# A change to a kernel

A Trainium2 kernel in raw Bass. Each change is traced through the code before it is run; then its result is given, and at the end why.

## The inputs

From the reference program:

~~~python
D_MODEL = 1024
BATCH = 1
SEQ = 1024
DEPTH = 1
DEC_BATCH = 8
DEC_SEQ = 8
PAST_LEN = 1024
PAGE_SIZE = 128
C_CONV = D_MODEL // 2
HEAD_DIM = 64
N_HEADS = D_MODEL // (2 * HEAD_DIM)
N_KV_HEADS = N_HEADS // 2
GROUP = N_HEADS // N_KV_HEADS
N_IDX_HEADS = 16
IDX_DIM = 64
TOPK_MAX = 256
Q_BLOCK = 128
CONV_WIDTH = 31
ROPE_THETA = 500000.0
ROPE_FRACTION = 4
D_MIX = C_CONV + N_HEADS * HEAD_DIM
D_FF = -(-(8 * D_MODEL) // (3 * 256)) * 256
IN_SPLIT_SIZES = (C_CONV, C_CONV, N_HEADS * HEAD_DIM, N_KV_HEADS * HEAD_DIM,
                  N_KV_HEADS * HEAD_DIM, N_IDX_HEADS * IDX_DIM, IDX_DIM)
D_IN = sum(IN_SPLIT_SIZES) + N_IDX_HEADS
kernel_name = 'hymba_conformer_dsa_decoder_step'
_drawn_inputs = setup_inputs
def setup_inputs(seed: int = 0) -> dict:
    key = jax.random.key(seed)
    ks = jax.random.split(key, 24)
    f32 = jnp.float32
    n_pages = PAST_LEN // PAGE_SIZE
    n_used = DEC_BATCH * n_pages
    n_pool = n_used + n_used // 4
    def nrm(k, shape, scale=1.0):
        return jax.random.normal(k, shape, f32) * scale
    page_table = jax.random.permutation(ks[0], n_pool)[:n_used].reshape(DEC_BATCH, n_pages).astype(jnp.int32)
    return {
        'x_prompt': nrm(ks[1], (BATCH, SEQ, D_MODEL)),
        'x_sample': nrm(ks[2], (DEC_BATCH, DEC_SEQ, D_MODEL)),
        'cache_k': nrm(ks[3], (DEPTH, n_pool, PAGE_SIZE, N_KV_HEADS, HEAD_DIM)),
        'cache_v': nrm(ks[4], (DEPTH, n_pool, PAGE_SIZE, N_KV_HEADS, HEAD_DIM)),
        'cache_idx_k': nrm(ks[5], (DEPTH, n_pool, PAGE_SIZE, IDX_DIM)),
        'state_conv': nrm(ks[6], (DEPTH, DEC_BATCH, CONV_WIDTH - 1, C_CONV), 0.5),
        'page_table': page_table,
        'attn_norm_g': 1.0 + nrm(ks[7], (DEPTH, D_MODEL), 0.1),
        'w_in': nrm(ks[8], (DEPTH, D_MODEL, D_IN), D_MODEL ** -0.5),
        'q_norm_g': 1.0 + nrm(ks[9], (DEPTH, HEAD_DIM), 0.1),
        'k_norm_g': 1.0 + nrm(ks[10], (DEPTH, HEAD_DIM), 0.1),
        'conv_dw_w': nrm(ks[11], (DEPTH, CONV_WIDTH, C_CONV), CONV_WIDTH ** -0.5),
        'conv_dw_b': nrm(ks[12], (DEPTH, C_CONV), 0.01),
        'conv_ln_g': 1.0 + nrm(ks[13], (DEPTH, C_CONV), 0.1),
        'conv_ln_b': nrm(ks[14], (DEPTH, C_CONV), 0.01),
        'w_out': nrm(ks[15], (DEPTH, D_MIX, D_MODEL), D_MIX ** -0.5),
        'ffn_norm_g': 1.0 + nrm(ks[16], (DEPTH, D_MODEL), 0.1),
        'w_gate': nrm(ks[17], (DEPTH, D_MODEL, D_FF), D_MODEL ** -0.5),
        'w_up': nrm(ks[18], (DEPTH, D_MODEL, D_FF), D_MODEL ** -0.5),
        'w_down': nrm(ks[19], (DEPTH, D_FF, D_MODEL), D_FF ** -0.5),
    }
def setup_inputs(seed=0):
    import zlib
    import numpy as np
    out = dict(_drawn_inputs(seed))
    spreads = {}
    factors = {'q_norm_g': 5.734, 'conv_dw_b': 6.399, 'conv_ln_b': 8.0}
    for name, (base, spread) in spreads.items():
        noise = np.random.default_rng([zlib.crc32(name.encode()), seed]).standard_normal(out[name].shape)
        drawn = base * np.exp(spread * noise) if base else spread * noise
        out[name] = __import__('jax').numpy.asarray(drawn.astype(out[name].dtype))
    for name, factor in factors.items():
        out[name] = (out[name] * factor).astype(out[name].dtype)
    return out
~~~

## The kernel

This version passes the check below. Parts that the changes do not touch are left out, as marked.

~~~python
from contextlib import ExitStack
import numpy as np
import concourse.bass as bass
from concourse import mybir
F32 = mybir.dt.float32
F32R = mybir.dt.float32r
BF16 = mybir.dt.bfloat16
I32 = mybir.dt.int32
ALU = mybir.AluOpType
ACT = mybir.ActivationFunctionType
AX_X = mybir.AxisListType.X
P = 128
D = 1024
S = 1024
NS, TS = 8, 8
PAST, PAGE = 1024, 128
NPG = PAST // PAGE
C = 512
NH, NKV, HD = 8, 4, 64
# ... lines 20 to 23 left out
KT = D // P
CT = C // P
SR = NS * TS
ROWS = S + SR
NT = S // P + 1
SAMPLE = NT - 1
# ... lines 30 to 32 left out
U_VAL, U_GATE, Q_AT, KV_AT = 0, C, 2 * C, 2 * C + NH * HD
# ... lines 34 to 39 left out
RMS_EPS, LN_EPS = 1e-6, 1e-5
RAW, SLOTS = 2, 6
N_KIW, N_QI, N_KV, N_Q, N_U, N_OUT, N_FFN = 0, 1, 9, 13, 17, 25, 33
FG = F // P // 2
BLOCKS = [(0, 384), (384, 768), (768, ROWS)]
ALL = [SAMPLE] + list(range(S // P))
SEL = [SAMPLE] + list(range(FIRST, S // P))
CHUNKS = [ALL, SEL, SEL, ALL, ALL, ALL, ALL]
BASE = [sum(len(c) for c in CHUNKS[:i]) for i in range(8)]
# ... lines 49 to 54 stand in the diff
def cols_of(t):
    return slice(t * P, t * P + rows_of(t))
def acc_at(t):
    return sum((j + 1) * P for j in range(FIRST, t))
def dve_parts(n):
    return max(0, n + 1 - 4 * NH)
def mask_at(t):
    return sum((j + 1) * P for j in range(t))
K_ID, K_TRI, K_COS, K_SIN = 0, P, 2 * P, 2 * P + NT * 16
# ... lines 64 to 69 left out
K_CB = K_CW + CT * W
K_LG = K_CB + CT
K_LB = K_LG + CT
K_IOTA = K_LB + CT
K_FEW = K_IOTA + 8
K_END = K_FEW + NSEL + 1
def shape_constants():
    f = np.zeros((P, K_END), np.float32)
    f[:, K_ID:K_ID + P] = np.eye(P)
    after = np.arange(P)[None, :] > np.arange(P)[:, None]
# ... lines 80 to 84 left out
    pos[:SR, SAMPLE] = PAST + np.arange(SR) % TS
# ... lines 86 to 102 left out
def decoder_program(nc, A, O):
    ctx = ExitStack()
    with ctx:
# ... lines 106 to 109 left out
        hi_t = sb("hi_t", [P, KT, ROWS], F32R)
        lo_t = sb("lo_t", [P, KT, ROWS], F32R)
# ... lines 112 to 115 left out
        kf = sb("kf", [P, K_END])
# ... lines 117 to 126 left out
        ones = sb("ones", [P, P])
# ... lines 128 to 130 left out
        lnr = sb("lnr", [P, NT])
# ... lines 132 to 189 left out
        ysq = at_w("ysq", 38912, [P, CT, 384])
        lnd = at_w("lnd", 45056, [P, 3, P])
# ... lines 192 to 196 left out
        v_new = at("v_new", 0, [TS, NS, NKV * HD])
# ... lines 198 to 210 left out
        ps = ctx.enter_context(nc.psum_tensor("ps", [P, 8, 512], F32))
# ... lines 212 to 214 left out
        consts_made = sem("consts_made")
# ... lines 216 to 273 left out
        conv_done = sem("conv_done")
        mean_mm = sem("mean_mm")
        yc_ready = sem("yc_ready")
        ysq_ready = sem("ysq_ready")
        var_mm = sem("var_mm")
        lnv_ready = sem("lnv_ready")
        lnr_ready = sem("lnr_ready")
        lnd_ready = sem("lnd_ready")
        lnb_mm = sem("lnb_mm")
        yn_ready = sem("yn_ready")
        silu_done = sem("silu_done")
        mixc_hi = sem("mixc_hi")
        mixc_lo = sem("mixc_lo")
        q_in = [sem(f"q_in{i}") for i in range(2)]
        qt_ps = sem("qt_ps")
        qt_ready = sem("qt_ready")
        qk_done = sem("qk_done")
        sm_done = sem("sm_done")
# ... lines 292 to 298 left out
        ot_ps = sem("ot_ps")
        mixa_hi = sem("mixa_hi")
        mixa_lo = sem("mixa_lo")
        sk_in = [sem(f"sk_in{i}") for i in range(2)]
        sv_in = [sem(f"sv_in{i}") for i in range(2)]
        vn_in = sem("vn_in")
# ... lines 305 to 331 left out
        ident = kf[:, K_ID:K_ID + P]
# ... lines 333 to 342 left out
        def _(sp):
# ... lines 344 to 357 left out
            def load_unit(n):
# ... lines 359 to 363 left out
                elif N_U <= n < N_OUT:
# ... lines 365 to 368 left out
            def load_x(o):
# ... lines 370 to 372 left out
                src = A["x_sample"] if t == SAMPLE else A["x_prompt"][cols_of(t), :]
                sp.dma_start(xin[0:rows_of(t), o % 3, :], src).then_inc(x_in[o % 3], 16)
# ... lines 375 to 378 left out
            sp.dma_start(kf[:, :], A["kf"]).then_inc(consts_in, 16)
# ... lines 380 to 385 left out
            sp.dma_start(O["conv_sample"][:, 0:PU - TS, :], A["state"][:, TS:PU, :]).then_inc(cst_out, 16)
# ... lines 387 to 410 left out
            for i in range(NT):
                if i >= 2:
                    sp.wait_ge(qt_ps, i - 1)
                r = rows_of(i)
# ... lines 415 to 428 left out
                    pg = sp.value_load(pages[0:1, b * NPG + j:b * NPG + j + 1], min_val=0,
                                       max_val=ck.shape[0] - 1)
                    sp.dma_start(v_b[b % 2][:, j, :],
                                 A["cache_v"][bass.ds(pg, 1)].rearrange("o s c -> s (o c)")
                                 ).then_inc(sv_in[b % 2], 16)
# ... lines 434 to 446 stand in the diff
                load_unit(25 + b)
                load_unit(26 + b)
                load_values(b)
                load_values(b + 1)
            sp.wait_ge(mixs_lo, 1)
            sp.wait_ge(mixs_hi, 1)
            sp.dma_start(x1[:, 0:SAMPLE, :], A["x_prompt"].rearrange("(t p) d -> p t d", p=P)).then_inc(x1_in, 16)
            sp.dma_start(x1[0:SR, SAMPLE, :], A["x_sample"]).then_inc(x1_in, 16)
# ... lines 455 to 467 left out
            for o in range(NT):
                t = ALL[o]
                sp.wait_ge(y_added, 1 + 2 * NT * (FG - 1) + 2 * o + 2)
                dst = O["y_sample"] if t == SAMPLE else O["y_prompt"][cols_of(t), :]
                sp.dma_start(dst, x1[0:rows_of(t), t, :]).then_inc(stores, 16)
            sp.wait_ge(stores, 16 * (6 + NT))
        @block.gpsimd
        def _(pool):
            pool.memset(half_neg[:, :], -0.5).then_inc(pool_step, 1)
            pool.memset(w_all[:, :, :], 0.0).then_inc(consts_made, 1)
            pool.memset(ones[:, :], 1.0 / C).then_inc(consts_made, 1)
# ... lines 479 to 488 left out
            def split(n):
# ... lines 490 to 495 left out
                pool.tensor_tensor(w_lo[:, n % SLOTS, 0:w], w_raw[:, n % RAW, 0:w],
                                   w_hi[:, n % SLOTS, 0:w].bitcast(F32), ALU.subtract).then_inc(split_lo, 1)
            def row_rs(q, r, width_):
                pool.wait_ge(ms_ready, q + 1)
                pool.tensor_scalar(rs[0:r, q:q + 1], ms[0:r, q:q + 1], 1.0 / width_, RMS_EPS,
                                   ALU.mult, ALU.add).then_inc(pool_step, 1)
# ... lines 502 to 504 left out
            def key_inverses():
                pool.wait_ge(head_ms, 1)
                m = SAMPLE * NKV
                pool.tensor_tensor(hk[:, 1, 0:m], hk[:, 0, 0:m], half_neg[:, 0:m], ALU.pow)
                pool.tensor_tensor(hk[0:SR, 1, m:], hk[0:SR, 0, m:], half_neg[0:SR, 0:NKV], ALU.pow).then_inc(head_rs, 1)
            def query_inverses(o):
                r = rows_of(ALL[o])
# ... lines 512 to 514 left out
            for o in range(NT):
                row_rs(o, rows_of(ALL[o]), D)
# ... lines 517 to 527 left out
            for k in range(len(BLOCKS)):
                pool.wait_ge(lnv_ready, k + 1)
                pool.tensor_tensor(lnr[:, 3 * k:3 * k + 3], lnr[:, 3 * k:3 * k + 3], half_neg[:, 0:3],
                                   ALU.pow).then_inc(lnr_ready, 1)
            pool.wait_ge(mixc_lo, len(BLOCKS))
# ... lines 533 to 535 left out
            for o in range(NT):
                row_rs(NT + o, rows_of(ALL[o]), D)
            for j in range(6):
                split(N_FFN + j)
            with pool.Fori(0, FG - 1) as g:
                for j in range(6):
# ... lines 542 to 546 left out
                    elif j == 4:
# ... lines 548 to 553 left out
                    pool.tensor_tensor(w_lo[:, slot, :], w_raw[:, raw, :], w_hi[:, slot, :].bitcast(F32),
                                       ALU.subtract).then_inc(split_lo, 1)
        @block.tensor
        def _(pe):
# ... lines 558 to 618 left out
            pe.transpose(ps[0:NI, 5, SR:2 * SR], wi_tok[0:SR, SAMPLE, :], ident[0:SR, 0:SR]).then_inc(kit_ps, 1)
            pe.wait_ge(kit_ready, 6)
            pe.matmul(ps[:, 5, 0:SR], kf[0:NI, K_E:K_E + P], wts[:, :], start=True, stop=True).then_inc(wx_done, 1)
# ... lines 622 to 660 left out
            for b in range(NS):
# ... lines 662 to 665 left out
                for j, (a, z) in enumerate(KB):
# ... lines 667 to 677 left out
            for t in range(S // P):
                for p in range(2):
                    pe.transpose(ps[:, 2 * p + t // 4, (t % 4) * P:(t % 4 + 1) * P],
                                 k_tok[:, t, p * P:(p + 1) * P], ident)
            for p in range(2):
                mm = pe.transpose(ps[:, 4, p * SR:(p + 1) * SR], k_tok[0:SR, SAMPLE, p * P:(p + 1) * P],
                                  ident[0:SR, 0:SR])
            mm.then_inc(kt_ps, 1)
            pe.wait_ge(kt_ready, 3)
            for ct in range(CT):
                for g in range(2):
                    n = N_U + 2 * ct + g
                    pe.wait_ge(split_lo, n + 1)
                    for j, (a, z) in enumerate(BLOCKS):
# ... lines 692 to 696 left out
                        for k in range(KT):
                            w = unit(n, k, P)
                            mm = three(ps[:, s % 8, 0:z - a], *w, hi_t[:, k, a:z], lo_t[:, k, a:z],
# ... lines 700 to 704 left out
            for ct in range(CT):
                pe.transpose(ps[0:PU, 0, ct * P:(ct + 1) * P], u_last[:, ct, 0:PU], ident)
                mm = pe.transpose(ps[0:SR, 1, ct * P:(ct + 1) * P], u_last[:, ct, PU:], ident)
            mm.then_inc(ut_ps, 1)
            pe.wait_ge(cst_ready, 2)
            NA = NH * (S // P)
            def query_transposes(i):
                pe.wait_ge(q_in[i % 2], 16 * (i // 2 + 1))
                if i > 1:
                    pe.wait_ge(mixa_hi, i - 1)
                    pe.wait_ge(mixa_lo, i - 1)
                r = rows_of(i)
                for j in range(4):
                    mm = pe.transpose(ps[:, 7, j * P:j * P + r], q_ld[0:r, i % 2, j * P:(j + 1) * P], ident[0:r, 0:r])
# ... lines 719 to 722 left out
            def scores(n):
                i, h = divmod(n, NH)
                if h == 0:
                    pe.wait_ge(qt_ready, i + 1)
                if n >= 2:
                    pe.wait_ge(sm_done, n - 1)
                kh, pair, j = head(h)
                half = slice(kh * HD, (kh + 1) * HD)
# ... lines 731 to 736 left out
            def turn(n):
# ... lines 738 to 743 left out
                for s in range(i + 1):
                    mm = pe.transpose(ps[:, 4 + s // 4, (s % 4) * P:(s % 4 + 1) * P],
                                      sm[:, n % 4, s * P:(s + 1) * P], ident)
# ... lines 747 to 752 left out
                if h == 0 and i > 0:
                    pe.wait_ge(o_ready, i)
                for s in range(i + 1):
                    mm = pe.matmul(ps[:, 6, h * HD:(h + 1) * HD], pt[:, n % 2, s * P:(s + 1) * P],
                                   v_tok[:, s, (h // 2) * HD:(h // 2 + 1) * HD], start=(s == 0), stop=(s == i))
                mm.then_inc(pv_done, 1)
# ... lines 759 to 767 stand in the diff
                    scores(n)
                if n >= 2 and n - 2 < NA:
                    turn(n - 2)
                if n >= 3:
                    values(n - 3)
                if n % NH == 5 and n < NA:
# ... lines 774 to 805 stand in the diff
                    pe.wait_ge(sk_in[par], 16 * NPG * (pr + 1))
                    pe.wait_ge(ktn_ready, b + 1)
                    if par == 0:
                        pe.wait_ge(qblk_ready, 1)
                        if pr > 0:
                            pe.wait_ge(sexp_done, pr)
                    rows = slice(par * SR, (par + 1) * SR)
                    for j, (a, z) in enumerate(KB):
# ... lines 814 to 819 left out
            def turn_outputs(pr):
# ... lines 821 to 823 left out
                for p in range(2):
                    mm = pe.transpose(ps[:, 7, p * P:(p + 1) * P], o_s[:, p * P:(p + 1) * P], ident)
                mm.then_inc(sot_ps, 1)
            sample_scores(0)
            for pr in range(NS // 2):
# ... lines 829 to 831 left out
                for s in range(NPG + 1):
                    w = P if s < NPG else TS
                    mm = pe.transpose(ps[0:w, 3 + s // 4, (s % 4) * P:(s % 4 + 1) * P],
                                      p_s[:, s * P:s * P + w], ident)
# ... lines 836 to 839 left out
                pe.wait_ge(vn_in, 16)
                for par in range(2):
                    b = 2 * pr + par
                    pe.wait_ge(sv_in[par], 16 * NPG * (pr + 1))
                    rows = slice(par * SR, (par + 1) * SR)
                    for s in range(NPG + 1):
                        k = P if s < NPG else TS
                        v = v_b[par][:, s, :] if s < NPG else v_new[:, b, :]
# ... lines 848 to 858 left out
            for o in range(NT):
                transpose_rows(NT + o, xn1[0:rows_of(ALL[o]), o % 2, :], rows_of(ALL[o]))
# ... lines 861 to 863 left out
            with pe.Fori(0, FG) as g:
                for c in range(2):
                    for gu in range(2):
                        n = N_FFN + 2 * c + gu
                        pe.wait_ge(split_lo, g * 6 + (n + 1))
                        for j, (a, z) in enumerate(BLOCKS):
                            done = 3 * c + j
                            pe.wait_ge(f_ready if gu else silu_f, g * 6 + (1 + max(0, done - 2)))
                            for k in range(KT):
                                w = unit(n, k, P)
                                mm = three(ps[:, 3 * gu + j, 0:z - a], *w, hi_t[:, k, a:z], lo_t[:, k, a:z],
# ... lines 875 to 879 left out
                for o in range(NT):
                    t = ALL[o]
                    r = rows_of(t)
# ... lines 883 to 892 left out
        def _(act):
            steps = [0]
            def link(ins):
                steps[0] += 1
                ins.then_inc(act_step, 1)
                act.wait_ge(act_step, steps[0])
            def square_rows(q, src, junk, r):
                if q > 0:
                    act.wait_ge(ms_ready, q)
                act.activation(junk[0:r, :], src, ACT.Square, accum_out=ms[0:r, q:q + 1]).then_inc(ms_ready, 1)
            def take_hi(q):
                t = ALL[q % NT]
                r = rows_of(t)
# ... lines 906 to 924 left out
            act.dma_start(O["ki_prompt"].rearrange("(t p) d -> p t d", p=P), kiw[:, 0:SAMPLE, 0:ID]).then_inc(stores, 16)
            act.dma_start(O["ki_sample"], kiw[0:SR, SAMPLE, 0:ID]).then_inc(stores, 16)
            for c in (1, 2):
                for o, t in enumerate(CHUNKS[c]):
                    r = rows_of(t)
                    act.wait_ge(proj_done, BASE[c] + o + 1)
                    act.activation(qi_tok[0:r, t - FIRST, (c - 1) * 512:c * 512],
                                   ps[0:r, 4 if t == SAMPLE else t, :], ACT.Copy).then_inc(proj_evac, 1)
            act.wait_ge(kit_ps, 1)
            for b in range(2):
                for half in range(2):
                    act.activation(ki_t[half * ID:(half + 1) * ID, b * 512:(b + 1) * 512], ps[0:ID, 6 + b, :],
                                   ACT.Copy).then_inc(kit_ready, 1)
            act.activation(kin_t[:, :], ps[0:ID, 5, 0:SR], ACT.Copy).then_inc(kit_ready, 1)
            act.activation(wts[:, :], ps[0:NI, 5, SR:2 * SR], ACT.Copy).then_inc(kit_ready, 1)
# ... lines 940 to 964 left out
            for b in range(NS):
                if b >= 2:
                    act.wait_ge(sidx_mm, b - 1)
                act.activation(kis_t[b % 2][:, PAST:SKEYS], kin_t[:, b * TS:(b + 1) * TS], ACT.Copy).then_inc(kin_done, 1)
# ... lines 969 to 972 left out
            def take_keys_values(o):
                t = CHUNKS[3][o]
                r = rows_of(t)
                src = ps[0:r, 4 if t == SAMPLE else t, :]
                act.wait_ge(proj_done, BASE[3] + o + 1)
                act.activation(v_tok[0:r, t, :], src[:, 256:512], ACT.Copy)
                act.activation(k_tok[0:r, t, :], src[:, 0:256], ACT.Copy).then_inc(proj_evac, 1)
            act.wait_ge(masks_ready, 1)
            for i in range(HALVINGS):
                act.wait_ge(sel_mid, i + 1)
                for k in COUNT_ACT:
                    work, place, r = select_tile(k)
                    act.activation(place, work, ACT.Sign, bias=s_mid[0:r, k:k + 1], scale=-1.0,
# ... lines 986 to 994 left out
            act.activation(hsq_k[:, 0:SAMPLE, :], k_tok[:, 0:SAMPLE, :], ACT.Square)
            act.activation(hsq_k[0:SR, SAMPLE, :], k_tok[0:SR, SAMPLE, :], ACT.Square).then_inc(head_sq, 1)
            for o in range(NT + 1):
                if o < NT:
                    t = ALL[o]
                    r = rows_of(t)
                    src = ps[0:r, 4 if t == SAMPLE else t, :]
# ... lines 1002 to 1005 left out
                    for a in range(2):
                        ins = act.activation(
                            qs[:, a * 256:(a + 1) * 256].rearrange("p (r k d) -> p k r d", r=2, k=2),
                            src[:, a * 256:(a + 1) * 256].rearrange("p (k r d) -> p k r d", k=2, r=2), ACT.Copy)
# ... lines 1010 to 1012 left out
                    act.activation(hsq[0:r, :], qs, ACT.Square).then_inc(proj_evac, 1)
                if o > 0:
                    r = rows_of(ALL[o - 1])
                    act.wait_ge(q_ready, o)
                    act.dma_start(q_scr[ALL[o - 1], 0:r, :], qst[0:r, (o - 1) % 3, :]).then_inc(q_out[(o - 1) % 3], 16)
                if o == 1:
                    act.wait_ge(k_ready, 1)
                    act.dma_start(O["k_prompt"].rearrange("(t p) d -> p t d", p=P), k_tok[:, 0:SAMPLE, :]).then_inc(stores, 16)
                    act.dma_start(O["k_sample"], k_tok[0:SR, SAMPLE, :]).then_inc(stores, 16)
                    act.dma_start(O["v_prompt"].rearrange("(t p) d -> p t d", p=P), v_tok[:, 0:SAMPLE, :]).then_inc(stores, 16)
                    act.dma_start(O["v_sample"].rearrange("b t c -> (b t) c"), v_tok[0:SR, SAMPLE, :]).then_inc(stores, 16)
# ... lines 1024 to 1026 left out
            for p in range(2):
                act.activation(k_t[:, p, 0:S], wide(2 * p, S), ACT.Copy).then_inc(kt_ready, 1)
            act.activation(k_t[:, :, S:ROWS], ps[:, 4, 0:2 * SR].rearrange("p (a c) -> p a c", a=2), ACT.Copy
                           ).then_inc(kt_ready, 1)
            act.wait_ge(stores, 16 * 6)
            for ct in range(CT):
                for j, (a, z) in enumerate(BLOCKS):
# ... lines 1034 to 1040 left out
            act.activation(cst[0:PU, 0, :], ps[0:PU, 0, :], ACT.Copy).then_inc(cst_ready, 1)
            act.activation(cst[:, 1, :], ps[0:SR, 1, :], ACT.Copy).then_inc(cst_ready, 1)
            act.wait_ge(cst_ready, 2)
            act.dma_start(O["conv_prompt"], cst[0:PU, 0, :]).then_inc(cst_out, 16)
            act.dma_start(O["conv_sample"][:, PU - TS:PU, :], cst[:, 1, :]).then_inc(cst_out, 16)
            NA = NH * (S // P)
            def take_queries(i):
                act.wait_ge(qt_ps, i + 1)
                r = rows_of(i)
                act.activation(q_t[:, i % 2, :, 0:r], ps[:, 7, :].rearrange("p (j c) -> p j c", j=4)[:, :, 0:r],
                               ACT.Copy).then_inc(qt_ready, 1)
            def exps(n):
# ... lines 1053 to 1055 left out
                act.activation(sm[:, n % 4, 0:keys], sm[:, n % 4, 0:keys], ACT.Exp, bias=stat[:, 0, n % 16:n % 16 + 1],
                               scale=HD ** -0.5, accum_out=stat[:, 1, n % 16:n % 16 + 1]).then_inc(exp_done, 1)
            def take_weights(n):
                keys = (n // NH + 1) * P
                act.wait_ge(pt_ps, n + 1)
                if n >= 2:
                    act.wait_ge(pv_done, n - 1)
                act.activation(pt[:, n % 2, 0:min(keys, 512)], ps[:, 4, 0:min(keys, 512)], ACT.Copy
                               ).then_inc(pt_act, 1)
            def take_outputs(i):
# ... lines 1066 to 1071 stand in the diff
                    if n % NH == 0 and n >= 2 * NH:
                        act.wait_ge(o_ready, n // NH - 1)
                    exps(n)
                if n >= 2 and n - 2 < NA:
# ... lines 1076 to 1094 stand in the diff
                               ).then_inc(sot_ready, 1)
            for pr in range(NS // 2):
                for par in range(2):
                    b = 2 * pr + par
                    if b == 0:
                        act.wait_ge(mixc_lo, len(BLOCKS))
                        act.wait_ge(mixa_lo, S // P)
# ... lines 1102 to 1104 left out
                    act.activation(kt_b[par][:, :, PAST:SKEYS], k_t[:, :, S + b * TS:S + (b + 1) * TS], ACT.Copy
# ... lines 1106 to 1110 left out
                act.activation(p_s[:, :], wide(0, SKEYS), ACT.Exp, bias=stat[:, 0, 0:1], scale=HD ** -0.5,
# ... lines 1112 to 1115 left out
                act.activation(pt_s[:, 0:NPG, :], wide(3, NPG * P).rearrange("p (s c) -> p s c", s=NPG), ACT.Copy
                               ).then_inc(spt_ready, 1)
                act.activation(pt_s[0:TS, NPG, :], ps[0:TS, 5, 0:P], ACT.Copy).then_inc(spt_ready, 1)
# ... lines 1119 to 1122 left out
            act.activation(hi_t[:, CT:KT, cols_of(SAMPLE)], mix_s[:, :, :], ACT.Copy).then_inc(mixs_hi, 1)
            for o in range(NT + 1):
                if o < NT:
                    t = ALL[o]
                    act.wait_ge(x1_ready, NT + o + 1)
                    square_rows(NT + o, x1[0:rows_of(t), t, :], sq1, rows_of(t))
# ... lines 1129 to 1132 left out
            with act.Fori(0, FG) as g:
                for m in range(7):
                    if m < 6:
                        a, z = BLOCKS[m % 3]
                        act.wait_ge(gate_mm, g * 6 + (m + 1))
                        act.wait_ge(f_ready, g * 6 + (1 + max(0, m - 1)))
                        act.activation(sg[:, m % 2, 0:z - a], ps[:, m % 3, 0:z - a], ACT.Silu).then_inc(silu_f, 1)
                    if m > 0:
                        c, j = divmod(m - 1, 3)
                        a, z = BLOCKS[j]
# ... lines 1143 to 1145 left out
                        act.activation(f_hi[:, c, a:z], ff[:, (m - 1) % 2, 0:z - a], ACT.Copy).then_inc(f_hi_ready, 1)
        @block.vector
        def _(dve):
            steps = [0]
            def link(ins):
                steps[0] += 1
                ins.then_inc(dve_step, 1)
                dve.wait_ge(dve_step, steps[0])
# ... lines 1154 to 1159 left out
            def take_lo(q):
                t = ALL[q % NT]
                r = rows_of(t)
                dve.wait_ge(hi_ready, q + 1)
                for half in range(2):
                    b = 2 * (q % NT % 4) + half
                    ks = slice(4 * half, 4 * half + 4)
                    ins = dve.tensor_tensor(lo_t[:, ks, cols_of(t)],
                                            ps[:, b, :].rearrange("p (k c) -> p k c", k=4)[:, :, 0:r],
                                            hi_t[:, ks, cols_of(t)].bitcast(F32), ALU.subtract)
                ins.then_inc(lo_ready, 1)
            def rope(x, cos, sin, t1, t2):
# ... lines 1172 to 1174 left out
                return dve.tensor_tensor(x[:, :, 0:16], t1, t2, ALU.add)
            def rope_tile(x, t, heads):
                r = rows_of(t)
                cos = kf[0:r, K_COS + 16 * t:K_COS + 16 * t + 16].unsqueeze(1).broadcast_to([r, heads, 16])
                sin = kf[0:r, K_SIN + 16 * t:K_SIN + 16 * t + 16].unsqueeze(1).broadcast_to([r, heads, 16])
                t1, t2 = (rt[0:r, i, 0:heads * 16].rearrange("p (h d) -> p h d", h=heads) for i in range(2))
                return rope(x, cos, sin, t1, t2)
            dve.memset(lnr[:, :], 1.0)
            link(dve.memset(rt[:, :, :], 0.0))
            dve.wait_ge(g_in, 16)
            for o in range(NT + 1):
                if o < NT:
                    r = rows_of(ALL[o])
# ... lines 1188 to 1192 left out
            for t0, t1, r in ((0, SAMPLE, P), (SAMPLE, NT, SR)):
                cos = kf[0:r, K_COS + 16 * t0:K_COS + 16 * t1].rearrange("p (t d) -> p t d", d=16)
                sin = kf[0:r, K_SIN + 16 * t0:K_SIN + 16 * t1].rearrange("p (t d) -> p t d", d=16)
# ... lines 1196 to 1208 left out
            dve.wait_ge(consts_made, 1)
# ... lines 1210 to 1213 left out
            for i in range(NSEL):
                t = FIRST + i
                a0, keys = acc_at(t), (t + 1) * P
                for h in range(NI):
# ... lines 1218 to 1220 left out
                    if h == 0:
                        dve.tensor_scalar(acc[:, a0:a0 + t * P], rl[:, n % 2, 0:t * P], w, None, ALU.mult)
                        dve.scalar_tensor_tensor(acc[:, a0 + t * P:a0 + keys], rl[:, n % 2, t * P:keys], w,
                                                 kf[:, K_TRI:K_TRI + P], ALU.mult, ALU.add).then_inc(acc_done, 1)
                    else:
                        dve.wait_ge(acc_done, n)
                        dve.scalar_tensor_tensor(acc[:, a0:a0 + keys], rl[:, n % 2, 0:keys], w, acc[:, a0:a0 + keys],
                                                 ALU.mult, ALU.add).then_inc(acc_done, 1)
# ... lines 1229 to 1247 left out
            dve.tensor_tensor(s_mid[:, :], s_lo[:, :], s_w[:, 0, :], ALU.add).then_inc(sel_mid, 1)
            dve.wait_ge(sel_mid, 1)
            for i in range(HALVINGS):
# ... lines 1251 to 1260 left out
                if i < HALVINGS - 1:
                    link(dve.tensor_tensor(s_lo[:, :], s_lo[:, :], s_add[:, :], ALU.add))
                    dve.tensor_tensor(s_mid[:, :], s_lo[:, :], s_w[:, i + 1, :], ALU.add).then_inc(sel_mid, 1)
# ... lines 1264 to 1311 left out
            for o in range(NT):
# ... lines 1313 to 1317 left out
                dve.tensor_scalar(hs[0:r, o % 2, :], hs[0:r, o % 2, :], 1.0 / HD, RMS_EPS,
                                  ALU.mult, ALU.add).then_inc(head_ms, 1)
# ... lines 1320 to 1372 left out
            def conv_taps(first, last):
                for q in range(first, last):
# ... lines 1375 to 1377 left out
                    w = kf[:, K_CW + q:K_CW + q + 1]
# ... lines 1379 to 1381 left out
                    if j == 0:
                        bias = kf[:, K_CB + ct:K_CB + ct + 1]
                        dve.tensor_scalar(yp, up, w, bias, ALU.mult, ALU.add)
                        link(dve.tensor_scalar(ys, un, w, bias, ALU.mult, ALU.add))
                    elif j < W - 1:
                        dve.scalar_tensor_tensor(yp, up, w, yp, ALU.mult, ALU.add)
                        link(dve.scalar_tensor_tensor(ys, un, w, ys, ALU.mult, ALU.add))
                    else:
                        dve.scalar_tensor_tensor(yp, up, w, yp, ALU.mult, ALU.add).then_inc(conv_done, 1)
                        dve.scalar_tensor_tensor(ys, un, w, ys, ALU.mult, ALU.add).then_inc(conv_done, 1)
# ... lines 1392 to 1396 left out
            for ct in range(CT):
                new = u[:, ct, PU + S:].rearrange("p (b w) -> p b w", b=NS)[:, :, PU:]
                for j, (a, z) in enumerate(BLOCKS):
# ... lines 1400 to 1416 left out
            NA = NH * (S // P)
            def mask_scores(n):
# ... lines 1419 to 1425 left out
                dve.tensor_tensor_reduce(sm[:, n % 4, 0:keys], wide(2 * (n % 2), keys),
                                         mneg[:, mask_at(i):mask_at(i) + keys], 1.0, -3.0e38, ALU.add, ALU.max,
                                         mx[:, n % 2:n % 2 + 1]).then_inc(sm_done, 1)
                dve.wait_ge(sm_done, n + 1)
# ... lines 1430 to 1445 left out
                    dve.wait_ge(ot_ps, i)
                dve.tensor_tensor(o_tok[:, :].rearrange("p (h d) -> p h d", d=HD),
                                  ps[:, 6, :].rearrange("p (h d) -> p h d", d=HD),
                                  rinv[:, :].unsqueeze(2).broadcast_to([P, NH, HD]), ALU.mult).then_inc(o_ready, 1)
            def lows(i):
# ... lines 1451 to 1458 stand in the diff
                if n >= 2 and n - 2 < NA:
                    take_weights(n - 2)
                if n < NA:
                    until = TAPS_BESIDE_U * (CT - 1) + -(-(CT * W - TAPS_BESIDE_U * (CT - 1)) * sum(weight[:n + 1])
                                                         // sum(weight))
                    conv_taps(taken, until)
                    taken = until
                if n % NH == 2 and n > NH:
# ... lines 1467 to 1499 stand in the diff
                kh, pair, j = (h // 2) % 2, h // 4, (h // 4) * 2 + h % 2
                half = slice(kh * HD, (kh + 1) * HD)
                ins = dve.tensor_copy(q_blk[half, :, pair, h * TS:(h + 1) * TS],
                                      q_t[half, 0, j, 0:SR].rearrange("p (b t) -> p b t", b=NS))
            ins.then_inc(qblk_ready, 1)
# ... lines 1505 to 1522 left out
            dve.tensor_tensor(lo_t[:, CT:KT, cols_of(SAMPLE)], mix_s[:, :, :],
                              hi_t[:, CT:KT, cols_of(SAMPLE)].bitcast(F32), ALU.subtract).then_inc(mixs_lo, 1)
            dve.wait_ge(x1_in, 32)
            for n in range(2 * NT):
                t, c = ALL[n % NT], n // NT
                r = rows_of(t)
                dve.wait_ge(proj_done, BASE[5] + n + 1)
                xs = x1[0:r, t, c * 512:(c + 1) * 512]
                dve.tensor_tensor(xs, xs, ps[0:r, 4 if t == SAMPLE else t, :], ALU.add).then_inc(x1_ready, 1)
            dve.wait_ge(g_in, 32)
            for o in range(NT + 1):
                if o < NT:
                    t = ALL[o]
                    r = rows_of(t)
# ... lines 1537 to 1541 left out
            with dve.Fori(0, FG) as g:
                for m in range(7):
                    if m < 6:
                        a, z = BLOCKS[m % 3]
# ... lines 1546 to 1552 left out
                    if m > 0:
                        c, j = divmod(m - 1, 3)
                        a, z = BLOCKS[j]
                        dve.wait_ge(f_hi_ready, g * 6 + m)
                        dve.tensor_tensor(f_lo[:, c, a:z], ff[:, (m - 1) % 2, 0:z - a], f_hi[:, c, a:z].bitcast(F32),
                                          ALU.subtract).then_inc(f_lo_ready, 1)
                dve.wait_ge(y_added, g * (2 * NT) + 1)
                for o in range(NT):
                    t = ALL[o]
                    r = rows_of(t)
                    for nh in range(2):
                        dve.wait_ge(down_mm, g * (2 * NT) + (2 * o + nh + 2))
                        xs = x1[0:r, t, nh * 512:(nh + 1) * 512]
                        dve.tensor_tensor(xs, xs, ps[0:r, 6 + nh, :], ALU.add).then_inc(y_added, 1)
_OUTS = [
    ("y_prompt", (S, D), (1, S, D)), ("y_sample", (SR, D), (NS, TS, D)),
    ("k_prompt", (S, NKV * HD), (1, 1, S, NKV, HD)), ("v_prompt", (S, NKV * HD), (1, 1, S, NKV, HD)),
    ("ki_prompt", (S, ID), (1, 1, S, ID)), ("conv_prompt", (W - 1, C), (1, 1, W - 1, C)),
    ("k_sample", (SR, NKV * HD), (1, NS, TS, NKV, HD)), ("v_sample", (NS, TS, NKV * HD), (1, NS, TS, NKV, HD)),
    ("ki_sample", (SR, ID), (1, NS, TS, ID)), ("conv_sample", (NS, W - 1, C), (1, NS, W - 1, C)),
]
def kernel(**inputs):
# ... lines 1575 to 1580 left out
    def spread(row, at, kf):
        kf[:, at:at + row.size] = row.reshape(1, -1)
# ... lines 1583 to 1587 left out
    f[:, K_CB:K_LG] = by_channel(a["conv_dw_b"][0])
    f[:, K_LG:K_LB] = by_channel(a["conv_ln_g"][0])
    f[:, K_LB:K_IOTA] = by_channel(a["conv_ln_b"][0])
# ... lines 1591 to 1605 left out
    O = {k: nc.dram_tensor(f"out_{k}", s, F32, kind="ExternalOutput").ap() for k, s, _ in _OUTS}
# ... lines 1607 to 1609 left out
~~~

## The check

Each version is built for the chip and then run in the instruction-level simulator with its race detector on. The run must end, and the outputs must be finite and agree with the reference within bounds. A version can fail by a data race, a semaphore race, a deadlock, NaN or inf, wrong values, a read of memory that it has not written, or a refusal by the build. The simulator fills memory that was never written with NaN and refuses most reads of bytes that still belong to an earlier tile.

## Change 1, to the kernel above

~~~diff
--- before.py
+++ after.py
@@ -49,6 +49,8 @@
 COUNT_ACT = (2, 4, NSEL)
 COUNT_DVE = tuple(k for k in range(NSEL + 1) if k not in COUNT_ACT)
 HALVINGS = 11
+CONV_TILES = 6
+LN_AT = (48, 49, 50, 55, 56, 57, 63, 64, 65)
 TAPS_BESIDE_U = 14
 def rows_of(t):
     return SR if t == SAMPLE else P
@@ -434,13 +436,13 @@
             sp.wait_ge(conv_done, 2 * CT)
             load_keys(0)
             load_values(0)
-            sp.wait_ge(mixa_lo, S // P)
-            sp.wait_ge(mixa_hi, S // P)
-            sp.dma_start(v_new[:, :, :], O["v_sample"].rearrange("b t c -> t b c")).then_inc(vn_in, 16)
             sp.wait_ge(mixc_lo, len(BLOCKS))
             sp.wait_ge(cst_out, 16 * 3)
             load_keys(1)
             load_values(1)
+            sp.wait_ge(mixa_lo, S // P)
+            sp.wait_ge(mixa_hi, S // P)
+            sp.dma_start(v_new[:, :, :], O["v_sample"].rearrange("b t c -> t b c")).then_inc(vn_in, 16)
             for b in range(2, NS, 2):
                 load_keys(b)
                 load_keys(b + 1)
@@ -759,9 +761,41 @@
             def output_transposes(i):
                 pe.wait_ge(o_ready, i + 1)
                 pe.wait_ge(qt_ready, min(i + 2, S // P + 1))
+                if sum(v < NH * (i + 1) + 3 for v in LN_AT) // 3 > 0:
+                    pe.wait_ge(yn_ready, sum(v < NH * (i + 1) + 3 for v in LN_AT) // 3)
                 for j in range(4):
                     mm = pe.transpose(ps[:, 7, j * P:(j + 1) * P], o_tok[:, j * P:(j + 1) * P], ident)
                 mm.then_inc(ot_ps, 1)
+            def layer_norm_sum(v):
+                k = v // 3
+                a, z = BLOCKS[k]
+                if v == 0:
+                    pe.wait_ge(conv_done, 2 * CT)
+                    pe.wait_ge(consts_made, 2)
+                if v % 3 == 0:
+                    pe.wait_ge(qt_ready, min(S // P + 1, (LN_AT[v] - 5) // NH + 2))
+                    pe.wait_ge(mixa_hi, (LN_AT[v] - 3) // NH)
+                    pe.wait_ge(mixa_lo, (LN_AT[v] - 3) // NH)
+                    if k > 0:
+                        pe.wait_ge(yn_ready, k)
+                    for ct in range(CT):
+                        mm = pe.matmul(ps[:, 7, 0:z - a], ones[:, :], y[:, ct, a:z], start=(ct == 0), stop=(ct == CT - 1))
+                    mm.then_inc(mean_mm, 1)
+                elif v % 3 == 1:
+                    pe.wait_ge(ysq_ready, k + 1)
+                    for t in range(3 * k, 3 * k + 3):
+                        r = rows_of(t)
+                        for ct in range(CT):
+                            mm = pe.matmul(ps[0:r, 7, t:t + 1], ysq[:, ct, t * P - a:t * P - a + r], ones[:, 0:1],
+                                           start=(ct == 0), stop=(ct == CT - 1))
+                    mm.then_inc(var_mm, 1)
+                else:
+                    pe.wait_ge(lnd_ready, k + 1)
+                    for t in range(3 * k, 3 * k + 3):
+                        r = rows_of(t)
+                        mm = pe.matmul(ps[:, 7, t * P - a:t * P - a + r], ones[0:r, :], lnd[0:r, t % 3, 0:r],
+                                       start=True, stop=True)
+                    mm.then_inc(lnb_mm, 1)
             query_transposes(0)
             for n in range(NA + 3):
                 if n < NA:
@@ -774,32 +808,11 @@
                     query_transposes(n // NH + 1)
                 if n % NH == 3 and n > NH:
                     output_transposes(n // NH - 1)
+                if n in LN_AT:
+                    layer_norm_sum(LN_AT.index(n))
             output_transposes(S // P - 1)
-            pe.wait_ge(conv_done, 2 * CT)
-            pe.wait_ge(consts_made, 2)
-            pe.wait_ge(sm_done, NA)
-            for k, (a, z) in enumerate(BLOCKS):
-                if k > 0:
-                    pe.wait_ge(yc_ready, k)
-                for ct in range(CT):
-                    mm = pe.matmul(ps[:, 2, 0:z - a], ones[:, :], y[:, ct, a:z], start=(ct == 0), stop=(ct == CT - 1))
-                mm.then_inc(mean_mm, 1)
-                pe.wait_ge(ysq_ready, k + 1)
-                for t in range(3 * k, 3 * k + 3):
-                    r = rows_of(t)
-                    for ct in range(CT):
-                        mm = pe.matmul(ps[0:r, 3, t:t + 1], ysq[:, ct, t * P - a:t * P - a + r], ones[:, 0:1],
-                                       start=(ct == 0), stop=(ct == CT - 1))
-                mm.then_inc(var_mm, 1)
-                pe.wait_ge(lnd_ready, k + 1)
-                for t in range(3 * k, 3 * k + 3):
-                    r = rows_of(t)
-                    mm = pe.matmul(ps[:, 4, t * P - a:t * P - a + r], ones[0:r, :], lnd[0:r, t % 3, 0:r],
-                                   start=True, stop=True)
-                mm.then_inc(lnb_mm, 1)
             pe.wait_ge(mixa_hi, S // P)
             pe.wait_ge(mixa_lo, S // P)
-            pe.wait_ge(yn_ready, len(BLOCKS))
             def sample_scores(pr):
                 for par in range(2):
                     b = 2 * pr + par
@@ -1066,6 +1079,21 @@
                 act.wait_ge(ot_ps, i + 1)
                 act.activation(hi_t[:, CT:KT, cols_of(i)], ps[:, 7, :].rearrange("p (j c) -> p j c", j=4), ACT.Copy
                                ).then_inc(mixa_hi, 1)
+            def layer_norm_step(v):
+                k = v // 3
+                a, z = BLOCKS[k]
+                if v % 3 == 0:
+                    act.wait_ge(yc_ready, k + 1)
+                    if k > 0:
+                        act.wait_ge(var_mm, k)
+                    act.activation(ysq[:, :, 0:z - a], y[:, :, a:z], ACT.Square).then_inc(ysq_ready, 1)
+                elif v % 3 == 2:
+                    act.wait_ge(yn_ready, k + 1)
+                    for ct in range(CT):
+                        ins = act.activation(y[:, ct, a:z], y[:, ct, a:z], ACT.Silu,
+                                             bias=kf[:, K_LB + ct:K_LB + ct + 1], scale=kf[:, K_LG + ct:K_LG + ct + 1])
+                    link(ins)
+                    act.activation(hi_t[:, 0:CT, a:z], y[:, :, a:z], ACT.Copy).then_inc(mixc_hi, 1)
             take_queries(0)
             for n in range(NA + 3):
                 if n < NA:
@@ -1076,19 +1104,11 @@
                     take_weights(n - 2)
                 if n % NH == 6 and n < NA:
                     take_queries(n // NH + 1)
-                if n % NH == 4 and n > NH or n == NA + 2:
-                    take_outputs(n // NH - 1 if n < NA else S // P - 1)
-            for k, (a, z) in enumerate(BLOCKS):
-                act.wait_ge(yc_ready, k + 1)
-                if k > 0:
-                    act.wait_ge(var_mm, k)
-                act.activation(ysq[:, :, 0:z - a], y[:, :, a:z], ACT.Square).then_inc(ysq_ready, 1)
-                act.wait_ge(yn_ready, k + 1)
-                for ct in range(CT):
-                    ins = act.activation(y[:, ct, a:z], y[:, ct, a:z], ACT.Silu, bias=kf[:, K_LB + ct:K_LB + ct + 1],
-                                         scale=kf[:, K_LG + ct:K_LG + ct + 1])
-                link(ins)
-                act.activation(hi_t[:, 0:CT, a:z], y[:, :, a:z], ACT.Copy).then_inc(mixc_hi, 1)
+                if n % NH == 4 and n > NH:
+                    take_outputs(n // NH - 1)
+                if n - 1 in LN_AT:
+                    layer_norm_step(LN_AT.index(n - 1))
+            take_outputs(S // P - 1)
             def take_sample_outputs(pr):
                 act.wait_ge(sot_ps, pr + 1)
                 act.activation(o_st[:, :, pr, :], ps[:, 7, 0:2 * P].rearrange("p (a c) -> p a c", a=2), ACT.Copy
@@ -1451,8 +1471,40 @@
                 dve.wait_ge(mixa_hi, i + 1)
                 dve.tensor_tensor(lo_t[:, CT:KT, cols_of(i)], ps[:, 7, :].rearrange("p (j c) -> p j c", j=4),
                                   hi_t[:, CT:KT, cols_of(i)].bitcast(F32), ALU.subtract).then_inc(mixa_lo, 1)
+            def layer_norm_step(v):
+                k = v // 3
+                a, z = BLOCKS[k]
+                if v % 3 == 0:
+                    dve.wait_ge(mean_mm, k + 1)
+                    for ct in range(CT):
+                        ins = dve.tensor_tensor(y[:, ct, a:z], y[:, ct, a:z], ps[:, 7, 0:z - a], ALU.subtract)
+                    ins.then_inc(yc_ready, 1)
+                elif v % 3 == 1:
+                    dve.wait_ge(var_mm, k + 1)
+                    if k == len(BLOCKS) - 1:
+                        dve.tensor_scalar(lnr[0:SR, SAMPLE:NT], ps[0:SR, 7, SAMPLE:NT], LN_EPS, None, ALU.add)
+                    full = slice(3 * k, min(3 * k + 3, SAMPLE))
+                    dve.tensor_scalar(lnr[:, full], ps[:, 7, full], LN_EPS, None, ALU.add).then_inc(lnv_ready, 1)
+                    dve.wait_ge(lnr_ready, k + 1)
+                    if k > 0:
+                        dve.wait_ge(lnb_mm, k)
+                    for t in range(3 * k, 3 * k + 3):
+                        r = rows_of(t)
+                        ins = dve.tensor_scalar(lnd[0:r, t % 3, 0:r], ident[0:r, 0:r], lnr[0:r, t:t + 1], float(C),
+                                                ALU.mult, ALU.mult)
+                    ins.then_inc(lnd_ready, 1)
+                else:
+                    dve.wait_ge(lnb_mm, k + 1)
+                    for ct in range(CT):
+                        ins = dve.tensor_tensor(y[:, ct, a:z], y[:, ct, a:z], ps[:, 7, 0:z - a], ALU.mult)
+                    ins.then_inc(yn_ready, 1)
+            def conv_lows(k):
+                a, z = BLOCKS[k]
+                dve.wait_ge(mixc_hi, k + 1)
+                dve.tensor_tensor(lo_t[:, 0:CT, a:z], y[:, :, a:z], hi_t[:, 0:CT, a:z].bitcast(F32), ALU.subtract
+                                  ).then_inc(mixc_lo, 1)
             taken = TAPS_BESIDE_U * (CT - 1)
-            weight = [n // NH + 1 for n in range(NA)]
+            weight = [n // NH + 1 if n < NH * CONV_TILES else 0 for n in range(NA)]
             for n in range(NA + 3):
                 if n < NA:
                     mask_scores(n)
@@ -1467,33 +1519,12 @@
                     outputs(n // NH - 1)
                 if n % NH == 4 and n > NH:
                     lows(n // NH - 1)
+                if n - 1 in LN_AT:
+                    layer_norm_step(LN_AT.index(n - 1))
+                if n - 2 in LN_AT[2::3]:
+                    conv_lows(LN_AT.index(n - 2) // 3)
+            conv_lows(len(BLOCKS) - 1)
             lows(S // P - 1)
-            dve.wait_ge(conv_done, 2 * CT)
-            for k, (a, z) in enumerate(BLOCKS):
-                dve.wait_ge(mean_mm, k + 1)
-                for ct in range(CT):
-                    ins = dve.tensor_tensor(y[:, ct, a:z], y[:, ct, a:z], ps[:, 2, 0:z - a], ALU.subtract)
-                ins.then_inc(yc_ready, 1)
-                dve.wait_ge(var_mm, k + 1)
-                if k == 2:
-                    dve.tensor_scalar(lnr[0:SR, SAMPLE:NT], ps[0:SR, 3, SAMPLE:NT], LN_EPS, None, ALU.add)
-                full = slice(3 * k, min(3 * k + 3, SAMPLE))
-                dve.tensor_scalar(lnr[:, full], ps[:, 3, full], LN_EPS, None, ALU.add).then_inc(lnv_ready, 1)
-                dve.wait_ge(lnr_ready, k + 1)
-                if k > 0:
-                    dve.wait_ge(lnb_mm, k)
-                for t in range(3 * k, 3 * k + 3):
-                    r = rows_of(t)
-                    ins = dve.tensor_scalar(lnd[0:r, t % 3, 0:r], ident[0:r, 0:r], lnr[0:r, t:t + 1], float(C),
-                                            ALU.mult, ALU.mult)
-                ins.then_inc(lnd_ready, 1)
-                dve.wait_ge(lnb_mm, k + 1)
-                for ct in range(CT):
-                    ins = dve.tensor_tensor(y[:, ct, a:z], y[:, ct, a:z], ps[:, 4, 0:z - a], ALU.mult)
-                ins.then_inc(yn_ready, 1)
-                dve.wait_ge(mixc_hi, k + 1)
-                dve.tensor_tensor(lo_t[:, 0:CT, a:z], y[:, :, a:z], hi_t[:, 0:CT, a:z].bitcast(F32), ALU.subtract
-                                  ).then_inc(mixc_lo, 1)
             link(dve.memset(q_blk[:, :, :, :], 0.0))
             dve.wait_ge(qt_ready, S // P + 1)
             for h in range(NH):
~~~

### Trace

1. Hunks in order.
 - Constants: `CONV_TILES = 6` and `LN_AT` (nine turn numbers).
 - SP: `v_new` and its two `mixa` waits move behind `load_keys(1)`/`load_values(1)`.
 - PE: `output_transposes` gains a `yn_ready` wait; `layer_norm_sum(v)` puts mean, variance and broadcast matmuls in bank 7, where banks 2, 3, 4 stood.
 - PE tail: the layer-norm block goes, with its waits on `sm_done` NA, `yc_ready` and the final `yn_ready`.
 - ACT: `layer_norm_step` runs in the loop; the last `take_outputs` moves after it.
 - DVE: `layer_norm_step`, `conv_lows`, new tap weights; the tail block goes.

2. Constants: NH = 8, NA = 64, loop n = 0..66. Bank 7 on PE in issue order:
 - 45 queries(6); 48, 49, 50 block 0; 51 outputs(5).
 - 53 queries(7); 55, 56, 57 block 1; 59 outputs(6).
 - 61 queries(8); 63, 64, 65 block 2; outputs(7) after the loop.

 The slots do not overlap in issue order; completion has to come from waits.

3. Does the mean matmul overwrite queries or outputs not yet evacuated? `pe.wait_ge(qt_ready, min(S // P + 1, (LN_AT[v] - 5) // NH + 2))` gives:
 - n=48: 43//8+2 = 7, so queries(6) are taken; `mixa` 45//8 = 5, so outputs 0..4 are taken.
 - n=55: 8, and `mixa` 6.
 - n=63: 9, and `mixa` 7.

 Each value names exactly the last users of the bank. `yn_ready` k adds the previous block's broadcast read.

4. Inside one block, does variance land on a mean still being read? Variance waits `ysq_ready` k+1. ACT raises that after `act.wait_ge(yc_ready, k + 1)`, and DVE raises `yc_ready` on the last of four in-order subtracts from bank 7. The broadcast waits `lnd_ready` k+1, which follows `lnr_ready`, which follows `lnv_ready` on the variance read. For k=2 the sample read `ps[0:SR, 7, SAMPLE:NT]` is issued ahead of the signalling read on the strict FIFO queue. Bank 7 is serial here.

5. Do the accumulation flags survive sharing? The Trainium skill's PSUM page says a first matmul clears the written bits of the whole bank in the touched quadrants. The variance groups t = 3k..3k+2 each finish their four matmuls before the next starts, and cleared bits leave data in place. The broadcast uses single-matmul groups. No open group is cut. Columns: t = 6, 7, 8 absolute for variance; for the broadcast, 1024-768 = 256 to 320. All lie within 512.

6. After the block, outputs(i) wait `yn_ready`:
 - i=4: turns below 43, count 0.
 - i=5: below 51, 3//3 = 1.
 - i=6: below 59, 2.
 - i=7: below 67, 3.

 DVE raises `yn_ready` on its last read of bank 7, so the transposes follow it. queries(7) and (8) wait `mixa_hi`/`mixa_lo` 6 and 7, hence come after outputs(5) and (6).

7. Deadlock, first block. Taps: the weight is zero from n=48, so `until` reaches CT*W at n=47 and `conv_done` reaches 8 without PE passing 48.
 - n=49: PE issues scores(49), turn(47), values(46), then waits `ysq_ready`. DVE needs scores(49) and turn(47), then runs v=0; ACT squares. PE moves.
 - n=50: DVE's outputs(5) need values(47), issued by PE before its wait. v=1 then raises `lnd_ready`.
 - n=51: values(48) needs `o_ready` 6, raised at DVE n=50; outputs(5) need `yn_ready` 1, from DVE n=51, whose inputs PE already issued.
 - n=52: ACT takes outputs(5), DVE runs lows(5), then `conv_lows(0)` on the `mixc_hi` that ACT raised at 51.

 Every wait points backwards.

8. Middle and last blocks. At n=56 ACT's `o_ready` 6 is already there; ysq waits `var_mm` 1, past. n=58 runs outputs(6), then v=5; n=59 runs `conv_lows(1)`. At n=64, turn(62) precedes PE's wait; n=65 turn(63); n=66 values(63), DVE outputs(7), v=8, ACT v=8. `conv_lows(2)` would fall at 67, outside the loop; the explicit call covers it. `n % NH == 4` last fires at 60, so `take_outputs(7)` after the loop is the only one for tile 7. No count is lost.

9. Removed waits on PE: `sm_done` NA protected banks 0 to 3 before `sample_scores`. `pe.wait_ge(mixa_lo, S // P)` remains; DVE raises its eighth in `lows(7)`, behind `mask_scores(63)` on the same queue. The removed `yn_ready` 3 is implied by outputs(7). `yc_ready` was for bank 2, now unused here.

10. Data hazards on `y`, `ysq`, `lnd`. ysq k is rewritten after `var_mm` k; lnd after `lnb_mm` k. Silu on `y` follows `yn_ready`; `conv_lows` reads after `mixc_hi`. In ACT, `link(ins)` orders Silu before the copy. `hi_t[:, 0:CT]` and the attention half `CT:KT` are disjoint. lnr column 8 from partition 64 on was set to 1.0 by the memset, so the pow reads written bytes. Operands keep their engines and fp32.

11. Are `ysq` (w offset 38912 to 45056) and `lnd` (to 46592) disjoint from the attention scratch, now live beside them? Before, they ran after `lows(7)`. The other `at_w` lines are left out; no overlap is printed.

12. SP: `load_keys(1)`/`load_values(1)` now need only `mixc_lo` 3 and `cst_out`, no longer `mixa` 8. Similarly `pool.wait_ge(mixc_lo, len(BLOCKS))`, before left-out lines, once implied that attention had ended. Now `conv_lows(2)` precedes `lows(7)`. Among what is still live then are `o_tok`, read by outputs(7), and `q_t`, read by the `q_blk` copies. `sm` and `pt` are done, since outputs(7) on DVE follows the last values. A race would need one of these to share bytes with those targets; their addresses are left out. `v_new` keeps its `mixa` waits, and ACT still waits `mixc_lo` and `mixa_lo` at b=0.

13. Semaphore ownership: each of `mean_mm`, `yc_ready`, `ysq_ready`, `var_mm`, `lnd_ready`, `lnb_mm`, `yn_ready`, `mixc_hi` and `mixc_lo` is raised by one engine in program order. `vn_in` gets a single 16.

14. Weighing: bank sharing, turn order and counts all close. The riskiest new access is the mean matmul into bank 7 between query and output transposes, closed by the `qt_ready` and `mixa` waits at `v % 3 == 0`. The remaining doubt is hidden aliasing (steps 11 and 12), which would show as a data race. The forecast is a pass.

Verdict before the run: it passes the check (chance of passing: 71 in 100).

### Result

The version passed the check.

## Why change 1 passed

A near version failed with a data race:

~~~text
PsumBankConflict: PSUM bank conflict (core 0): DVE READ(ps) and the earlier PE WRITE(ps) both use PSUM bank 7, partitions 0-31, and nothing orders them: the earlier instruction is PE instruction #2603 and engine DVE is only synchronized with PE instructions through #2591.
Prior Instruction I-6582 :  PE Matmult out=[dt.float32@ps_set+3968:[[4096, 128], [1, 128]]] in=[dt.float32@kf_set:[[1023, 128], [1, 128]], dt.float32@o_tok_83_set+384:[[512, 128], [1, 128]]] start_tensor_calc=True stop_tensor_calc=True is_transpose=True tile_size=(128, 128) tile_position=(0, 0)  update:S[ot_ps]++1
[cut]
~~~

From that version to this one:

~~~diff
--- before.py
+++ after.py
@@ -51,5 +51,5 @@
 HALVINGS = 11
 CONV_TILES = 6
-LN_AT = (48, 49, 50, 55, 56, 57, 58, 63, 64)
+LN_AT = (48, 49, 50, 55, 56, 57, 63, 64, 65)
 TAPS_BESIDE_U = 14
 def rows_of(t):
~~~

All of layer norm now shares PSUM bank 7 with the query and output transposes, and it is easiest to break where `output_transposes(i)` writes over a mean that DVE has not read. Its guard is `pe.wait_ge(yn_ready, sum(v < NH * (i + 1) + 3 for v in LN_AT) // 3)`. The floor counts finished blocks only, so it protects only if every `LN_AT` triple falls wholly between two other users. Here 55, 56, 57 precede turn 59 and 63, 64, 65 follow turn 61, so outputs(6) wait for 6 // 3 = 2 and no block is open.

The near version put block 2's mean at turn 58. At 59 the count is 7, and 7 // 3 is still 2: nothing waits for DVE's `yc_ready` subtract of block 2. The message's write, offset 3968 = 7 * 512 + 384, reads `o_tok` and updates `ot_ps`: the last transpose of an `output_transposes` call, and outputs(6) is the only call whose guard this turn list leaves short. The DVE read is that subtract, since the later DVE reads of bank 7, from `lows(6)` on, wait on counts that PE or ACT raises only after this write. The subtract waits for the mean matmul of turn 58, but the message finds DVE synchronized with PE only through #2591, short of the write at #2603. The PSUM page forbids unsynchronised use of one bank and quadrant by two engines; the guard and the turn list come from the code.

On a chip. No chip run of this version is shown, and a pass in the simulator leaves that open.

The trace in hindsight. The forecast was right. Steps 2 and 6 decided it: step 2 lists the users of bank 7 in turn order and finds that they do not overlap, and step 6 recounts the `yn_ready` waits as 0, 1, 2, 3. Step 14 names the entry waits of the mean matmul as the closing line; the near version failed on leaving, at the guard of step 6. Steps 11 and 12 rested on left-out addresses, of the `at_w` tensors beside `ysq` and `lnd`, `o_tok` among them, and of the load targets; the pass settles those doubts for the simulator.

To carry over. When several multi-step users share one PSUM bank and a wait is computed by rounding down to finished blocks, list every user in issue order and check that no block is still open when another user writes the bank.
